# A change to a kernel

A Trainium2 kernel in raw Bass. Each change is traced through the code before it is run; then its result is given, and at the end why.

## The inputs

From the reference program:

~~~python
D_MODEL = 1024
BATCH = 1
SEQ = 512
DEPTH = 1
PLE_DIM = 256
D_MIX = D_MODEL
W_GRP = D_MIX // 4
N_HEADS_GRP = 4
HEAD_DIM = W_GRP // N_HEADS_GRP
GMLP_CHUNK = 128
RGLRU_CONV = 4
RGLRU_C = 8.0
HGRN_CHUNK = 64
POOL_WINDOWS = (2, 4, 8, 16)
D_FF = 2816
FFN_CONV = 3
EPS = 1e-6
COLS_A = 2 * W_GRP
COLS_B = 2 * W_GRP
COLS_C = 4 * W_GRP
COLS_D = W_GRP
OFF_B = COLS_A
OFF_C = OFF_B + COLS_B
OFF_D = OFF_C + COLS_C
D_PROJ = OFF_D + COLS_D
DEPTH_2 = 2
HEAD_DIM_2 = 64
ATTN_Q_HEADS = 8
ATTN_KV_HEADS = 2
ATTN_GROUP = ATTN_Q_HEADS // ATTN_KV_HEADS
ATTN_WIDTH = ATTN_Q_HEADS * HEAD_DIM_2
ATTN_KV_WIDTH = ATTN_KV_HEADS * HEAD_DIM_2
WINDOW = 128
ATTN_BLOCK = 128
RWKV_HEADS = 8
RWKV_WIDTH = RWKV_HEADS * HEAD_DIM_2
DECAY_LORA = 64
ICLR_LORA = 64
GATE_LORA = 128
RWKV_SIZES = (RWKV_WIDTH, RWKV_WIDTH, RWKV_WIDTH, DECAY_LORA, ICLR_LORA, GATE_LORA)
RWKV_COLS = sum(RWKV_SIZES)
RWKV_LN_EPS = 64e-5
RET_HEADS = 8
RET_WIDTH = RET_HEADS * HEAD_DIM_2
RET_CHUNK = 128
def setup_inputs(seed=0):
    out = dict(first_inputs(seed))
    for name, value in second_inputs(seed + 1).items():
        if name != "x":
            out[name + "_2"] = value
    return out
def setup_inputs(seed=0):
    import zlib
    import numpy as np
    out = dict(_drawn_inputs(seed))
    spreads = {}
    factors = {'a_ln_g': 8.0,
     'a_ln_b': 7.787,
     'b_ba': 8.0,
     'b_bx': 8.0,
     'c_norm_g': 5.286,
     'norm2_g': 2.71,
     'norm3_g': 26.327,
     'attn_q_norm_g_2': 8.0,
     'attn_k_norm_g_2': 8.0,
     'attn_sinks_2': 147.906,
     'rwkv_w2_2': 8.0,
     'rwkv_a0_2': 3.614,
     'rwkv_k_k_2': 7.183,
     'rwkv_k_a_2': 5.912,
     'rwkv_lnx_g_2': 6.065,
     'rwkv_lnx_b_2': 5.984,
     'norm2_g_2': 2.706}
    for name, (base, spread) in spreads.items():
        noise = np.random.default_rng([zlib.crc32(name.encode()), seed]).standard_normal(out[name].shape)
        drawn = base * np.exp(spread * noise) if base else spread * noise
        out[name] = jnp.asarray(drawn.astype(out[name].dtype))
    for name, factor in factors.items():
        out[name] = (out[name] * factor).astype(out[name].dtype)
    return out
~~~

## The kernel

This version passes the check below. Parts that the changes do not touch are left out, as marked.

~~~python
from contextlib import ExitStack
import numpy as np
import concourse.bass as bass
from concourse import mybir
F32, F32R, U32 = mybir.dt.float32, mybir.dt.float32r, mybir.dt.uint32
ACT, ALU = mybir.ActivationFunctionType, mybir.AluOpType
AX = mybir.AxisListType
P = 128
T = 512
NT = T // P
D = 1024
DC = D // P
LAYERS = 2
HD = 64
CH = 64
FFC = 2816 // P
# ... lines 17 to 20 left out
B1_IN, X_OUT, O_PAIRS, PE_PAIRS = 9, 4, 24, 8
# ... lines 22 to 28 left out
U_CW, U_CB, U_BA, U_BX, U_LAM, U_CN, U_DS, U_FW, U_FB = 0, 8, 10, 12, 14, 16, 18, 20, 20 + 3 * 2 * FFC
U_N = U_FB + 2 * FFC
def shape_constants():
# ... lines 32 to 53 left out
    row, col = (i % CH)[:, None], np.arange(CH)[None, :]
# ... lines 55 to 58 left out
    lev = [(i[:, None] // (2 * m) == i[None, :] // (2 * m)) & (i[:, None] % (2 * m) < m) & (i[None, :] % (2 * m) >= m)
           for m in (1, 2, 4, 8, 16, 32, 64)]
# ... lines 61 to 80 left out
def build(nc, dram, out):
    ctx = ExitStack()
    with ctx:
        at = [16512]
# ... lines 85 to 106 left out
        y_hi, _ = place("y_hi", (DC, T), F32R)
        y_lo, _ = place("y_lo", (DC, T), F32R)
        m1 = {}
# ... lines 110 to 113 left out
        def states(n):
            return z[:, 8 + n // 2, (n % 2) * 2 * P:(n % 2 + 1) * 2 * P]
        att, _ = place("att", (2, 2, 4, P))
        sml, _ = place("sml", (64,))
        assert at[0] <= 229376, at[0]
        at[0] = base
# ... lines 120 to 122 left out
        at[0] = base
        for name, shape in RETAT:
            K[name], _ = place(name, shape)
        at[0] = max(end, at[0])
# ... lines 127 to 153 left out
        at[0] = scratch
# ... lines 155 to 162 left out
        at[0] = mixer
# ... lines 164 to 169 left out
        at[0] = mixer
# ... lines 171 to 174 left out
        at[0] = max(end_rt, at[0])
        an["k"], _ = place("an_k", (2, P + T))
        assert at[0] <= 229376, at[0]
        at[0] = mixer
# ... lines 179 to 182 left out
        bank = [ctx.enter_context(nc.psum_tensor(f"bank{s}", [P, T], F32)) for s in range(6)]
# ... lines 184 to 194 left out
        y_ready, x_in, squared = sem("y_ready"), [sem(f"x_in{c}") for c in range(DC)], sem("squared")
# ... lines 196 to 199 left out
        s1 = {n: sem("b1_" + n) for n in (
            "z", "vT", "iev", "act1", "vn", "wm", "sv", "conv", "ri", "sig", "la", "ea", "mlt", "scan", "hx", "rh", "hl", "qs", "lv",
            "ex", "qk", "sc", "scev", "sca", "free", "ed", "edx", "kh", "qe", "khT", "khv", "o", "kv", "st", "on", "os", "osq", "pool", "dwy", "sqr",
            "gel", "sil")}
# ... lines 204 to 277 left out
        def _(pool):
# ... lines 279 to 328 left out
            top, low, both = slice(0, HD), slice(HD, P), slice(0, P)
# ... lines 330 to 354 left out
            split_pair((4, 4), B1_IN + 3)
            split(X_OUT, (4, 4), B1_IN + X_OUT)
            I = ffn_split(B1_IN + 2 * X_OUT)
            split(PE_PAIRS, (DC, 2), I)
            with pool.Fori(0, LAYERS) as l:
# ... lines 360 to 362 left out
                for j in range(4):
                    high_part(0, I + 2 * j + 1, DC * P)
                    for lev in range(1, 6):
                        if lev == 3:
                            low_part(0, I + 2 * j + 1, DC * P)
                        elif lev == 4:
                            high_part(1, I + 2 * j + 1, DC * P)
                        elif lev == 5:
                            low_part(1, I + 2 * j + 1, DC * P)
                        if lev == 1:
                            pool.wait_ge(s2["scev"], l * 16 + 4 * j + 2)
                        elif lev > 2:
# ... lines 375 to 392 left out
        def _(pe):
# ... lines 394 to 398 left out
            def slot(s, I, a, chunks, early=False):
                hi, lo = a
                if early:
                    pe.wait_ge(w_half[s], I + 1)
                else:
                    pe.wait_ge(w_split[s], I + 2)
                pe.wait_ge(acc_free[s], I + 1)
                pe.sem_inc(pe_turn, 1)
                n = len(chunks)
                for m, v in ((0, hi), (0, lo), (1, hi)):
                    w = (w_hi, w_lo)[m]
                    if early and m == 1:
                        pe.wait_ge(w_split[s], I + 2)
                        pe.sem_inc(pe_turn, 1)
                    for k, c in enumerate(chunks):
                        last = mm(acc[s][:], w[:, s, k * P:(k + 1) * P], v[:, c, :], v is hi and m == 0 and k == 0, m == 1 and k == n - 1)
                    if v is lo:
                        last.then_inc(hi_done[s], 1)
                last.then_inc(slot_done[s], 1)
            def late(s, I, a, chunks, ready, count, order=None):
# ... lines 419 to 422 left out
                for i, k in enumerate(order or range(n)):
                    w, c = slice(k * P, (k + 1) * P), chunks[k]
                    pe.wait_ge(ready, count + i + 1)
# ... lines 426 to 431 left out
            def normed(pairs, I, count, stat):
                late(0, I, xg, full, xg_ready, count)
                stats(stat)
                slot(1, I, xg, full)
                slots(pairs - 1, I + 1, xg, full)
# ... lines 437 to 441 left out
            def hid_slots(I, n, count, ahead=0):
                if not ahead:
                    late(0, I, hid, range(n), hid_ready, count)
                    slot(1, I, hid, range(n))
                else:
                    pe.wait_ge(w_split[0], I + 2)
                    pe.wait_ge(acc_free[0], I + 1)
                    for k in range(n - 1):
                        pe.wait_ge(hid_ready, count + k + 1)
# ... lines 451 to 455 left out
                    pe.wait_ge(hid_ready, count + n)
# ... lines 457 to 464 left out
            def slots(pairs, I0, a, chunks):
                with pe.Fori(0, pairs) as i:
                    for s in range(2):
                        slot(s, I0 + i, a, chunks)
            xg, hid, yy, em = (xg_hi, xg_lo), (hid_hi, hid_lo), (y_hi, y_lo), (emb_hi, emb_lo)
            y1, y2, four = (y1_hi, y1_lo), (y2_hi, y2_lo), range(4)
            full = range(DC)
            def stats(count):
                pe.wait_ge(sumsq_ready, count)
                pe.sem_inc(pe_turn, 1)
                mm(bank[5][:], K["ones"][:], sumsq[:], True, True).then_inc(stat_ready, 1)
            def feed_forward(I, hid0, xg0, stat, ahead=0):
                for k, n in enumerate(PARTS):
                    if k == 0:
                        normed(n, I, xg0, stat)
                    else:
                        slots(n, I, xg, full)
# ... lines 482 to 487 left out
            late(0, 0, xg, full, xg_ready, 0)
            stats(1)
            slot(1, 0, xg, full)
            def pair(i):
                for s in range(2):
                    slot(s, i, xg, full)
# ... lines 494 to 503 left out
            for k, name in enumerate(("wa", "wx")):
                for j in range(2):
                    last = mm(bank[2 + 2 * k + j][:], K[name][:, j, :], m1["ta"][:, j, :], True, True)
            last.then_inc(s1["ri"], 1)
            pair(3)
            slot(0, 4, xg, full)
            pe.wait_ge(s1["z"], 4)
            transposed(0, m1["tg"])
            slot(1, 4, xg, full)
# ... lines 513 to 515 left out
            vtok = z[:, 14:16, :].rearrange("p a b -> p (a b)").rearrange("p (n c) -> p n c", n=NT)
            for j in range(2):
                for n in range(NT):
                    for p in range(2):
                        h = 2 * j + p
                        last = mm(bank[j][p * HD:(p + 1) * HD, n * P:(n + 1) * P], vtok[:, n, h * HD:(h + 1) * HD],
# ... lines 522 to 534 stand in the diff
                        pe.wait_ge(s1["gel"], 1)
                    for tile in range(2):
                        for j in range(2):
                            for p in range(2):
                                sl = slice((2 * half + tile) * P, (2 * half + tile + 1) * P)
                                r = slice(p * HD, (p + 1) * HD)
                                kk, qq = (m1[("tc", "th")[lev % 2]], m1[("tb", "tg")[lev % 2]]) if lev < 7 else (m1["te"], z[:, 6:8, :])
                                last = mm(bank[2 * (count % 2) + p][:, (2 * tile + j) * P:(2 * tile + j + 1) * P],
                                          kk[r, j, sl], qq[r, j, sl], True, True)
                    last.then_inc(s1["sc"], 1)
                    count += 1
                if lev == 0:
# ... lines 547 to 554 stand in the diff
                    for n in range(NT - 1):
                        for j in range(2):
                            o = bank[4 + n // 2][:, (2 * (n % 2) + j) * P:(2 * (n % 2) + j + 1) * P]
                            last = nc.tensor.transpose(o, z[:, 8 + j, n * P:(n + 1) * P], K["ident"][:])
                    last.then_inc(s1["khT"], 1)
                if lev == KV_LEV:
                    pe.wait_ge(s1["khv"], 1)
                    for n in range(NT - 1):
                        for j in range(2):
# ... lines 564 to 582 stand in the diff
                        h = 2 * j + p
                        last = mm(bank[4 + j][p * HD:(p + 1) * HD, n * P:(n + 1) * P], itok[:, n, h * HD:(h + 1) * HD],
                                  att[:, n // 2, p, 2 * (n % 2) + j, :], False, True, True)
                last.then_inc(s1["os"], 1)
            pe.wait_ge(s1["pool"], 1)
# ... lines 588 to 594 stand in the diff
            slot(1, B1_IN + 3, yy, four)
            rest = range(4, DC)
            late(0, B1_IN + X_OUT, yy, rest, y_ready, 4, (2, 3, 0, 1))
            slot(1, B1_IN + X_OUT, yy, rest)
            slots(X_OUT - 1, B1_IN + X_OUT + 1, yy, rest)
            I = feed_forward(B1_IN + 2 * X_OUT, 0, DC, 2, 10)
            late(0, I, xg, full, xg_ready, 2 * DC)
            stats(3)
            slot(1, I, em, range(2))
            with pe.Fori(1, PE_PAIRS) as i:
                slot(0, I + i, xg, full, early=True)
                slot(1, I + i, em, range(2), early=True)
            stats(4)
            with pe.Fori(0, LAYERS) as l:
# ... lines 609 to 628 left out
                both = [(0, 0), (1, 1), (0, 1), (1, 0)]
# ... lines 630 to 633 left out
                def col(n):
                    return slice(n * CH, (n + 1) * CH)
# ... lines 636 to 640 left out
                def sums(j, k):
# ... lines 642 to 644 left out
                    to, frm, at = bank[k // 2], rw[("sq", "bon")[k // 2]], slice(k % 2 * 2 * P, (k % 2 + 1) * 2 * P)
                    last = head_sums(to[:, at], frm[:, at])
# ... lines 647 to 652 left out
                def rwkv_pair(j):
# ... lines 654 to 677 left out
                    for n in range(NT):
                        for p, c in both:
# ... lines 680 to 685 left out
                    for n in range(NT):
                        for p, c in both:
# ... lines 688 to 696 left out
                    for lev in range(1, 6):
# ... lines 698 to 703 left out
                        for n in range(NT):
                            for p, c in corners:
                                last = mm(bank[1 + p][other(p, c), col(n)], rw["TL"][half[c], lev % 2, p, n, :], X[half[c], p, n, :], True, True)
                        last.then_inc(s2["y"], 2)
                        if lev == 2:
                            fill(3)
                            after("scev", j, 4, 4)
                            for n in range(NT):
                                for p, c in corners:
                                    last = mm(bank[(5, 0)[p]][other(p, c), col(n)],
                                              SCK[half[c], p, n, 0, :], rw["tokV"][half[c], n, half[p]], True, True)
                            last.then_inc(s2["w"], 1)
                        elif lev == 3 and j < 3:
# ... lines 717 to 723 left out
                        for n in range(NT):
                            for p, c in corners:
                                h = other(p, c)
                                last = mm(bank[3 + p][half[c], col(n)], Y[h, p, n, :], G[h, p, n, :], True, True)
# ... lines 728 to 739 left out
                    for n in range(NT):
                        for p, c in both:
# ... lines 742 to 744 left out
                    for n in range(NT):
                        for p, c in both:
                            mm(bank[2 + c][half[p], col(n)], SCB[half[c], p, n, 2, :], AU[half[c], p, n, 1, :], n == 0, False, True)
                    for n in range(NT):
                        for p, c in both:
                            last = mm(bank[2 + c][half[p], col(n)], rw["tokK"][half[c], n, half[p]], rw["tokV"][half[c], n, half[p]],
                                      False, True, True)
                    last.then_inc(s2["dd"], 1)
                    for n in range(NT):
                        for p, c in both:
                            mm(bank[4 + c][half[p], col(n)], AU[half[c], p, n, 1, :], SCB[half[c], p, n, 1, :], n == 0, False, True)
                    for n in range(NT):
                        for p, c in both:
                            last = mm(bank[4 + c][half[p], col(n)], rw["tokV"][half[c], n, half[p]], SCK[half[c], p, n, 1, :],
# ... lines 759 to 855 left out
                for n in range(NT):
# ... lines 857 to 891 left out
                    slot(0, F + 1, xg, full)
# ... lines 893 to 900 left out
                    slot(1, F + 1, y1, four)
                I = O + 2 * NT
                for n in range(NT):
                    F = I + 2 * n
                    slot(0, F, xg, full)
# ... lines 906 to 908 left out
                    slot(1, F, y2, four)
                    slot(0, F + 1, xg, full)
# ... lines 911 to 917 left out
                    slot(1, F + 1, y2, four)
# ... lines 919 to 931 left out
                slot(0, I, xg, full)
                pe.wait_ge(s4["done"], l * NT + NT)
                pe.sem_inc(pe_turn, 1)
                slot(1, I, y1, four)
                with pe.Fori(1, DC) as j:
                    slot(0, I + j, xg, full)
                    slot(1, I + j, y1, four)
# ... lines 939 to 943 left out
        def _(dve):
# ... lines 945 to 947 left out
            def tt(o, a, b, op=ALU.mult):
                return v.tensor_tensor(o, a, b, op)
            def done(s, I):
                dve.wait_ge(slot_done[s], I + 2)
            def splitted(hi, lo, src):
                v.tensor_copy(hi, src)
                dve.drain()
                return tt(lo, src, bits(hi), ALU.subtract)
# ... lines 956 to 985 left out
            def hidden(j, gate, val, h=None):
# ... lines 987 to 989 left out
                splitted(hid_hi[:, j, :], hid_lo[:, j, :], h).then_inc(hid_ready, 1)
# ... lines 991 to 1019 left out
            ms(m1["td"][:])
            ms(att[:])
            dve.wait_ge(first_in, load_wait * len(FIRST))
            def take(i, s, dst):
                scaled(s, i, dst[:, s, :]).then_inc(acc_free[s], 1)
                if s == 1:
                    dve.drain()
                    dve.sem_inc(s1["z"], 1)
            for s in range(2):
                take(0, s, z[:, 2:4, :])
# ... lines 1030 to 1032 left out
            def col(k):
                return vec[:, k:k + 1]
            for j in range(2):
                v.tensor_copy(m1["td"][:, j, 16:], z[:, 2 + j, :])
            dve.drain()
            for j in range(2):
                v.tensor_scalar(m1["ta"][:, j, :], m1["td"][:, j, 16:16 + T], col(U_CW + 4 * j + 3), col(U_CB + j), ALU.mult, ALU.add)
            dve.drain()
            for k in range(3):
                for j in range(2):
                    v.scalar_tensor_tensor(m1["ta"][:, j, :], m1["td"][:, j, 13 + k:13 + k + T], col(U_CW + 4 * j + k),
                                           m1["ta"][:, j, :], ALU.mult, ALU.add)
                dve.drain()
                if k == 0:
                    take(1, 0, z[:, 4:6, :])
            dve.sem_inc(s1["conv"], 1)
            lam, lp = vec[:, U_LAM:U_LAM + 2], [sml[:, 8 + 2 * k:10 + 2 * k] for k in range(8)]
            v.tensor_scalar(lp[0], lam, -1.0, 0.0, ALU.mult, ALU.max)
            v.tensor_scalar(lp[1], lam, -1.0, None, ALU.mult)
            dve.drain()
            tt(lp[1], lp[1], lam, ALU.min)
            dve.drain()
# ... lines 1055 to 1060 stand in the diff
            v.reciprocal(lp[3], lp[3])
            dve.drain()
            tt(lp[3], lp[3], lp[2])
            dve.drain()
            tt(lp[4], lp[3], lp[3])
# ... lines 1066 to 1069 left out
                dve.drain()
                v.tensor_scalar(lp[5], lp[5], 1.0 / k, None, ALU.add)
                dve.drain()
            tt(lp[5], lp[5], lp[3])
            dve.drain()
# ... lines 1075 to 1083 stand in the diff
            tt(m1["ta"][:], m1["ta"][:], z[:, 16:18, :])
            dve.drain()
            dve.sem_inc(s1["mlt"], 1)
            take(3, 0, m1["tg"])
            dve.wait_ge(s1["sil"], 1)
            v.scalar_tensor_tensor(m1["th"][:], zf, 0.0, m1["tf"][:], ALU.min, ALU.subtract)
            take(3, 1, m1["tg"])
            lf = m1["td"][:, :, 0:T]
            for j in range(2):
                v.tensor_tensor_scan(lf[:, j, :], K["reset128"][:], m1["th"][:, j, :], 0.0, ALU.mult, ALU.add)
            dve.drain()
            dve.sem_inc(s1["free"], 1)
            def decays(lev):
                m, e = 1 << lev, m1[("tf", "ta")[lev % 2]]
# ... lines 1098 to 1102 left out
            def decayed(lev):
                m, e, k = 1 << lev, m1[("tf", "ta")[lev % 2]], lev % 2
                for second, dst, src in ((1, ("tb", "tg")[k], z[:, 6:8, :]), (0, ("tc", "th")[k], m1["te"][:])):
# ... lines 1106 to 1110 left out
            def chosen(lev):
                for half in range(2):
# ... lines 1113 to 1116 left out
                    dve.sem_inc(s1["scev"], 1)
            def added(tiles):
# ... lines 1119 to 1122 left out
                for n in tiles:
                    for j in range(2):
                        for p in range(2):
                            r, c = slice(p * HD, (p + 1) * HD), slice(j * P + p * HD, j * P + (p + 1) * HD)
                            new = bank[4 + n // 2][r, (n % 2) * 2 * P + c.start:(n % 2) * 2 * P + c.stop]
                            if n == 0:
                                v.tensor_copy(states(n)[r, c], new)
                            else:
                                v.scalar_tensor_tensor(states(n)[r, c], states(n - 1)[r, c], sml[r, 56 + 4 * j + n:57 + 4 * j + n], new,
# ... lines 1132 to 1139 stand in the diff
            take(4, 0, z[:, 0:2, :])
            dve.wait_ge(s1["scan"], 1)
            tt(m1["tb"][:], m1["tb"][:], z[:, 16:18, :])
            dve.drain()
            dve.sem_inc(s1["hx"], 1)
            dve.wait_ge(s1["act1"], 2)
            st = sml[:, 24:48].rearrange("p (n c) -> p n c", n=NT)
            ag = sml[:, 48:56].rearrange("p (n c) -> p n c", n=NT)
# ... lines 1148 to 1154 left out
            take(4, 1, z[:, 0:2, :])
            dve.wait_ge(s1["sqr"], 1)
            for n in range(NT):
                v.tensor_scalar(vtok[:, n, :], vtok[:, n, :], ag[:, n, 0:1], sml[:, n:n + 1], ALU.subtract, ALU.mult)
# ... lines 1159 to 1164 left out
            take(5, 0, z[:, 6:8, :])
            dve.wait_ge(s1["rh"], 1)
            tt(m1["ta"][:], m1["ta"][:], m1["tb"][:])
            dve.drain()
            for j in range(2):
                v.tensor_tensor_scan(m1["tb"][:, j, :], m1["tc"][:, j, :], m1["ta"][:, j, :], 0.0, ALU.mult, ALU.add)
# ... lines 1171 to 1180 stand in the diff
                tt(r3(m1["tg"][:, j, :], NT), r3(bank[j][:], NT), mid(K["bs"][:, j, :], NT), ALU.add)
            dve.drain()
# ... lines 1183 to 1189 stand in the diff
                if lev == 1:
# ... lines 1191 to 1238 stand in the diff
            add_to_x(B1_IN + X_OUT, DC)
            norm_end(2)
            I, pre = B1_IN + 2 * X_OUT, 0
            fw = vec[:, U_FW:U_FW + 6 * FFC].rearrange("p (i s k) -> p i s k", s=2, k=3)
            fb = vec[:, U_FB:U_FB + 2 * FFC].rearrange("p (i s) -> p i s", s=2)
            for k, n in enumerate(PARTS):
                if k == 1:
                    dve.wait_ge(first_in, load_wait * (len(FIRST) + 1))
                    for j in range(2):
                        splitted(emb_hi[:, j, :], emb_lo[:, j, :], emb[:, j, :])
# ... lines 1249 to 1285 left out
            def squares(j, count):
                dve.wait_ge(hi_ready, 3 * DC + count)
                tt(sumsq[:], sumsq[:], bank[2 + j % 2][:], ALU.add)
                tt(sumsq_fin, sumsq_fin, bank[4 - 4 * (j % 2)][:], ALU.add)
            def low_half(c, count):
                dve.wait_ge(hi_ready, 3 * DC + count)
# ... lines 1292 to 1315 left out
            with dve.Fori(0, LAYERS) as l:
# ... lines 1317 to 1340 left out
                def decays(j, step):
# ... lines 1342 to 1347 left out
                    elif step == 2:
# ... lines 1349 to 1351 left out
                    elif step == 4:
# ... lines 1353 to 1356 left out
                    elif step == 5:
                        v.scalar_tensor_tensor(kp, kp, 1.0, zk, ALU.add, ALU.mult)
                        dve.drain()
                    elif step == 6:
# ... lines 1361 to 1376 left out
                def low(j):
# ... lines 1378 to 1397 left out
                def rwkv_pair(j):
                    F = I + 2 * j
                    def take(s, k):
                        scaled(s, F + k, z_rt[:, 4 * j + 2 * k + s, :]).then_inc(acc_free[s], 1)
                    def key_scores(p):
                        tt(rw["SCK"][:, p].rearrange("p n s t -> p n (s t)"), r3(bank[(5, 0)[p]][:], NT), mid(K["rwmask"][:], NT))
                        say("scev")
# ... lines 1405 to 1465 left out
                    v.tensor_copy(rw["S"][:, 1, :], bank[2][:, 0:HD])
# ... lines 1467 to 1476 left out
                        v.scalar_tensor_tensor(rw["S"][:, i + 1, :], rw["S"][:, i, :], rw["pc"][:, n, c:c + 1],
                                               bank[2 + c][:, n * HD:(n + 1) * HD], ALU.mult, ALU.add)
# ... lines 1479 to 1647 left out
                with dve.Fori(0, DC) as j:
# ... lines 1649 to 1652 left out
                    splitted(hid_hi[:, j, :], hid_lo[:, j, :], ffn["h"][:]).then_inc(hid_ready, 1)
# ... lines 1654 to 1662 left out
        def _(act):
            def fn(o, i, f, **kw):
                return nc.scalar.activation(o, i, f, **kw)
            def rsqrt(o, sums, n, eps=None):
                if eps is None:
                    fn(o, sums, ACT.Ln)
                else:
                    fn(o, sums, ACT.Ln, scale=1.0 / n, bias=K["eps"][:, eps:eps + 1])
                act.drain()
                return fn(o, o, ACT.Exp, scale=-0.5)
            LOG_EXP, EXP_TANH, SIGMOID, SILU, GELU, SQRT = (
                "natural_log_exp_and_others", "exp_and_others", "sigmoid_and_others", "silu_and_others",
                "gelu_apprx_tanh_and_others", "sqrt_and_others")
            def table(name):
                nc.scalar.preload_act_table_set(name)
            def roots(count, load=True):
                if load:
                    table(LOG_EXP)
                act.wait_ge(stat_ready, count)
                act.sem_inc(act_turn, 1)
                rsqrt(rstd[:], bank[5][:], D, 0).then_inc(root_ready, 1)
            def high_halves(added, gain):
                table(LOG_EXP)
                for j in range(DC):
# ... lines 1687 to 1689 left out
                    fn(bank[j % 2][:], x[:, j, :], ACT.Identity, scale=g)
                    fn(xg_hi[:, j, :], x[:, j, :], ACT.Identity, scale=g)
                    fn(bank[2 + j % 2][:], x[:, j, :], ACT.Square).then_inc(hi_ready, 1)
            def gates(n, pre0, f, name, src="t"):
                table(name)
# ... lines 1695 to 1698 left out
            table(LOG_EXP)
            act.wait_ge(keep_in, load_wait * (len(KEEP) - 1))
            for c in range(DC):
# ... lines 1702 to 1704 left out
                fn(xg_hi[:, c, :], x[:, c, :], ACT.Identity, scale=K["gains"][:, G_N1, c:c + 1])
                fn(bank[c % 4][:], x[:, c, :], ACT.Square).then_inc(hi_ready, 1)
# ... lines 1707 to 1710 left out
            lp = [sml[:, 8 + 2 * k:10 + 2 * k] for k in range(8)]
            act.wait_ge(s1["la"], 1)
            fn(lp[2], lp[1], ACT.Exp).then_inc(s1["ea"], 1)
            table(GELU)
            act.wait_ge(s1["z"], 2)
            fn(z[:, 4:6, :], z[:, 4:6, :], ACT.Gelu_apprx_tanh).then_inc(s1["act1"], 1)
            table(SIGMOID)
            act.wait_ge(s1["ri"], 1)
            for j in range(2):
                fn(z[:, 2 + j, :], bank[2 + j][:], ACT.Sigmoid, bias=vec[:, U_BA + j:U_BA + j + 1])
            for j in range(2):
                last = fn(z[:, 16 + j, :], bank[4 + j][:], ACT.Sigmoid, bias=vec[:, U_BX + j:U_BX + j + 1])
            last.then_inc(s1["sig"], 1)
            act.wait_ge(s1["z"], 3)
            fn(m1["te"][:], z[:, 8:10, :], ACT.Sigmoid, scale=-1.0)
            table(LOG_EXP)
            fn(m1["tf"][:], z[:, 8:10, :], ACT.Abs)
            act.drain()
            fn(m1["tf"][:], m1["tf"][:], ACT.Exp, scale=-1.0)
            act.drain()
            fn(m1["tf"][:], m1["tf"][:], ACT.Ln, bias=1.0).then_inc(s1["sil"], 1)
            table(EXP_TANH)
            act.wait_ge(s1["mlt"], 1)
            fn(m1["tc"][:], z[:, 2:4, :], ACT.Exp, scale=-1.0)
            fn(m1["tb"][:], z[:, 2:4, :], ACT.Tanh)
            table(LOG_EXP)
            act.drain()
            inv = z[:, 16:18, :]
            fn(inv, m1["tb"][:], ACT.Ln, bias=1.0)
            act.drain()
            fn(inv, inv, ACT.Exp, scale=-1.0).then_inc(s1["scan"], 1)
            def decay(lev):
                act.wait_ge(s1["ex"], lev + 1)
                e = m1[("tf", "ta")[lev % 2]]
                fn(e[:], e[:], ACT.Abs)
                act.drain()
                fn(e[:], e[:], ACT.Exp, scale=-1.0).then_inc(s1["hl"], 1)
            decay(0)
            table(GELU)
# ... lines 1750 to 1753 left out
            table(LOG_EXP)
            act.wait_ge(s1["lv"], 1)
            ag = sml[:, 48:56].rearrange("p (n c) -> p n c", n=NT)
            rsqrt(sml[:, 0:4], ag[:, :, 1], 1, 0).then_inc(s1["sqr"], 1)
            table(SQRT)
            act.wait_ge(s1["hx"], 1)
            fn(m1["tb"][:], m1["tb"][:], ACT.Sqrt, scale=2.0).then_inc(s1["rh"], 1)
            table(GELU)
            act.wait_ge(s1["z"], 5)
            fn(z[:, 0:2, :], z[:, 0:2, :], ACT.Gelu_apprx_tanh).then_inc(s1["act1"], 1)
            table(SILU)
            act.wait_ge(s1["z"], 6)
            fn(z[:, 6:8, :], z[:, 6:8, :], ACT.Silu).then_inc(s1["qs"], 1)
            table(LOG_EXP)
            decay(1)
            decay(2)
            act.wait_ge(s1["vT"], 2)
            for b in range(2):
                last = fn(z[:, 16 + b, :], bank[4 + b][:], ACT.Copy)
            last.then_inc(s1["iev"], 1)
            decay(3)
            decay(4)
            act.wait_ge(s1["ed"], 1)
            fn(z[:, 8:10, :], z[:, 8:10, :], ACT.Exp)
            fn(z[:, 14:16, :], m1["td"][:, :, 0:T], ACT.Exp)
# ... lines 1779 to 1796 stand in the diff
                    for p in range(2):
# ... lines 1798 to 1809 stand in the diff
            high_halves(DC, G_N3)
            roots(3, False)
            table(SIGMOID)
            def finished(j):
                act.wait_ge(x_ready, 2 * DC + j + 1)
                fn(bank[2 + j % 2][:], x[:, j, :], ACT.Square)
                fn(bank[4 - 4 * (j % 2)][:], x[:, j, :], ACT.Square, scale=K["gains"][:, G_FIN, j:j + 1])
                fn(x[:, j, :], x[:, j, :], ACT.Identity, scale=K["gains"][:, G_FIN, j:j + 1]).then_inc(hi_ready, 1)
            def high_half(c):
                fn(xg_hi[:, c, :], x[:, c, :], ACT.Identity, scale=K["gains"][:, G_L, c:c + 1]).then_inc(hi_ready, 1)
# ... lines 1820 to 1834 left out
            with act.Fori(0, LAYERS) as l:
                roots(2 * l + 5)
                table(SIGMOID)
# ... lines 1838 to 1847 left out
                def sigmoids(j):
                    after("wa", j, 1, 1)
                    fn(rw["eM"][:], bank[0][:], ACT.Sigmoid, bias=vcol(V_W0 + j))
                    fn(rw["a"][:], bank[5][:], ACT.Sigmoid, bias=vcol(V_A0 + j)).then_inc(s2["sig"], 1)
                def keys(j):
                    fn(rw["kk"][:], z_rw[:, 4 + j, :], ACT.Identity, scale=vcol(V_KK + j))
                    fn(rw["sq"][:], z_rw[:, 4 + j, :], ACT.Square, scale=vcol(V_KK + j)).then_inc(s2["kks"], 1)
                def exponentials(j):
                    after("L", j, 1, 1)
                    fn(rw["AR"][:, :, 0, :], r3(rw["eM"][:], NT), ACT.Exp, scale=-DECAY)
                    act.drain()
                    fn(rw["eM"][:], rw["Lr"][:], ACT.Exp, scale=DECAY)
                def to_end(j):
                    for i in range(8):
                        at = slice(i * CH, (i + 1) * CH)
                        fn(rw["Dl"][:, at], rw["Lr"][:, at], ACT.Exp, scale=DECAY, bias=rw["end"][:, i:i + 1])
                def swapped(p, src):
                    G = rw["G"][:, p].rearrange("p n t -> p (n t)")
                    if p == 0:
                        last = fn(G, src, ACT.Copy)
                    else:
                        for c in range(2):
                            last = fn(G[(1 - c) * HD:(2 - c) * HD, :], src[c * HD:(c + 1) * HD, :], ACT.Copy)
                    last.then_inc(s2["gev"], 1)
                def read_out(j):
                    after("yo", j, 1, 1)
                    y = z_rw[:, 4 + j, :].rearrange("p (n c t) -> p n c t", n=NT, c=2)
                    for c in range(2):
                        fn(y[:, :, c, :], r3(bank[4 + c][:, 0:T // 2], NT), ACT.Copy)
                def spread(j):
                    act.drain()
                    fn(rw["Lr"][:], z_rw[:, 4 + j, :], ACT.Square).then_inc(s2["ysq"], 1)
                    after("yvar", j, 1, 1)
                    rsqrt(rw["Lr"][:], bank[3][:], HD, 1).then_inc(s2["yroot"], 1)
                def rwkv_pair(j):
                    if j > 0:
                        read_out(j - 1)
                    fn(rw["AR"][:, :, 1, :], r3(rw["Lr"][:], NT), ACT.Exp, scale=-DECAY).then_inc(s2["exp"], 1)
# ... lines 1886 to 1890 left out
                    fn(rw["tokV"][:].rearrange("p n e -> p (n e)"), bank[0][:], ACT.Copy)
                    fn(rw["tokK"][:].rearrange("p n e -> p (n e)"), bank[5][:], ACT.Copy).then_inc(s2["tok"], 1)
                    after("tr", j, 2, 2)
                    fn(rw["AW"][:, :, 0, 0, :], r3(bank[2][:], NT)[:, :, 0:HD], ACT.Copy)
                    for c in range(2):
                        fn(rw["AW"][(1 - c) * HD:(2 - c) * HD, :, 1, 0, :], r3(bank[2][c * HD:(c + 1) * HD, :], NT)[:, :, HD:P], ACT.Copy)
                    for p in range(2):
                        last = fn(rw["SCB"][:, p, :, 2, :], r3(bank[1][:], NT)[:, :, p * HD:(p + 1) * HD], ACT.Copy)
# ... lines 1899 to 1901 left out
                    if j < 3:
                        table(SIGMOID)
                    for lev in range(1, 6):
# ... lines 1905 to 1912 left out
                        if lev == 2:
                            after("w", j, 1, 1)
                            for p in range(2):
                                last = fn(rw["AW"][:, :, p, 1, :], r3(bank[(5, 0)[p]][:, 0:T // 2], NT), ACT.Copy)
                            last.then_inc(s2["wev"], 1)
                        elif lev == 3 and j < 3:
                            table(LOG_EXP)
                    after("au", j, 1, 1)
                    fn(rw["AU"][:, 0].rearrange("p n s t -> p (n s t)"), bank[0][:], ACT.Copy).then_inc(s2["auev"], 1)
                    after("tq", j, 1, 1)
                    for c in range(2):
                        last = fn(rw["T"][:, :, c, :], r3(bank[c][:], NT)[:, :, HD:P], ACT.Copy)
# ... lines 1925 to 1933 left out
                table(LOG_EXP)
# ... lines 1935 to 1944 left out
                def root_of(count, pairs):
                    act.wait_ge(s4["ss"], AT_PAIRS * l + count)
                    act.sem_inc(act_turn, 1)
                    for o, b in pairs:
                        fn(o, bank[b][:], ACT.Ln, scale=1.0 / HD, bias=K["eps"][:, 0:1])
                    act.drain()
                    for o, b in pairs:
                        last = fn(o, o, ACT.Exp, scale=-0.5)
# ... lines 1953 to 1956 left out
                fn(z_at[:, 5, :], bank[5][:], ACT.Copy).then_inc(s4["root"], 1)
                table(SILU)
# ... lines 1959 to 1963 left out
                for n in range(NT):
                    after(s3, "vT", n)
                    fn(rt["vt"][:], bank[5][:], ACT.Copy).then_inc(s3["vt"], 1)
                    if n > 0:
                        after(s3, "done", n - 1)
                    fn(rt["gs"][:], tile_of(z_rt, 8, 4, n), ACT.Silu).then_inc(s3["silu"], 1)
                    table(SIGMOID)
                    gate_sigmoid(2 * n)
                    table(LOG_EXP)
                    after(s3, "osum", n)
                    rsqrt(rt["sq"][:], r3(bank[4][:], 4), HD, 0).then_inc(s3["root"], 1)
                    table(SIGMOID)
                    after(s4, "kn", n)
                    for kv in range(2):
                        r, q, at_n = slice(kv * HD, (kv + 1) * HD), slice((1 - kv) * HD, (2 - kv) * HD), slice(n * P + P, n * P + 2 * P)
                        last = fn(an["k"][q, kv, at_n], an["k"][r, kv, at_n], ACT.Copy)
# ... lines 1980 to 2034 left out
def lay_out(a):
# ... lines 2036 to 2047 left out
    both = [c for j in range(FFC) for c in (j, FFC + j)]
    def ffn(name, up, down):
        pairs, at = slots(up, both), 0
# ... lines 2051 to 2070 left out
    for l in range(LAYERS):
        w = {k[:-2]: v[l] for k, v in a.items() if k.endswith("_2")}
        s = slots(w["w_in"]).reshape(-1, P, DC * P)
        def take(order):
            return s[np.asarray(order)].reshape(-1, 2, P, DC * P)
# ... lines 2076 to 2083 left out
        pairs, at = np.stack([gate, up], 1), 0
# ... lines 2085 to 2111 left out
~~~

## The check

Each version is built for the chip and then run in the instruction-level simulator with its race detector on. The run must end, and the outputs must be finite and agree with the reference within bounds. A version can fail by a data race, a semaphore race, a deadlock, NaN or inf, wrong values, a read of memory that it has not written, or a refusal by the build. The simulator fills memory that was never written with NaN and refuses most reads of bytes that still belong to an earlier tile.

## Change 1, to the kernel above

~~~diff
--- before.py
+++ after.py
@@ -522,13 +522,14 @@
                                   K["ws"][:, h, :], True, True)
             last.then_inc(s1["sv"], 1)
             pair(6)
+            slot(0, 7, xg, full)
             itok = z[:, 16:18, :].rearrange("p (s t) c -> p s (t c)", s=1)[:, 0, :].rearrange("p (n c) -> p n c", n=NT)
             count = 0
             for lev in range(8):
                 pe.wait_ge(s1["qk"], lev + 1)
                 for half in range(2):
-                    if count >= 12:
-                        pe.wait_ge(s1["sca"], count - 11)
+                    if count >= 10:
+                        pe.wait_ge(s1["sca"], count - 9)
                     elif count >= 2:
                         pe.wait_ge(s1["scev"], count - 1)
                     elif count == 0:
@@ -547,8 +548,8 @@
                     pe.wait_ge(s1["z"], 7)
                     pe.wait_ge(s1["sig"], 1)
                     transposed(4, m1["th"])
-                if lev < 4:
-                    slot(lev % 2, 7 + lev // 2, xg, full)
+                if lev < 3:
+                    slot((lev + 1) % 2, 7 + (lev + 1) // 2, xg, full)
                 if lev == KH_LEV:
                     pe.wait_ge(s1["kh"], 1)
                     pe.wait_ge(s1["iev"], 1)
@@ -564,19 +565,18 @@
                             last = mm(bank[4 + n // 2][:, (2 * (n % 2) + j) * P:(2 * (n % 2) + j + 1) * P], states(n)[:, j * P:(j + 1) * P],
                                       itok[:, n, j * P:(j + 1) * P], True, True)
                     last.then_inc(s1["kv"], 1)
-                if 4 <= lev < 7:
-                    if lev == 4:
+                if 3 <= lev < 7:
+                    if lev == 3:
                         pe.wait_ge(y_ready, 4)
-                    for s in range(2):
-                        slot(s, B1_IN + lev - 4, yy, four)
+                    for s in range(2 if lev < 6 else 1):
+                        slot(s, B1_IN + lev - 3, yy, four)
             pe.wait_ge(s1["st"], NT - 1)
             pe.wait_ge(s1["qe"], 1)
             for j in range(2):
                 for n in range(1, NT):
                     sl = slice(n * P, (n + 1) * P)
                     mm(bank[4 + j][:, sl], states(n - 1)[:, j * P:(j + 1) * P], z[:, 14 + j, sl], n == 1, False, True)
-            pe.wait_ge(s1["scev"], 12)
-            pe.wait_ge(s1["sca"], 4)
+            pe.wait_ge(s1["scev"], 10)
             for j in range(2):
                 for n in range(NT):
                     for p in range(2):
@@ -588,7 +588,6 @@
             for j in range(2):
                 last = mm(bank[2 + j][:], K["dw"][:, j, :], z[:, 12 + j, :], True, True)
             last.then_inc(s1["dwy"], 1)
-            slot(0, B1_IN + 3, yy, four)
             for j in range(2):
                 pe.wait_ge(s1["osq"], j + 1)
                 head_sums(bank[j][:], m1["ta"][:, j, :]).then_inc(s1["on"], 1)
@@ -1055,6 +1054,8 @@
             dve.sem_inc(s1["la"], 1)
             take(1, 1, z[:, 4:6, :])
             tt(K["ws"][:], K["ws"][:], mid(K["causal"][:], 4)).then_inc(s1["wm"], 1)
+            zf = z[:, 8:10, :]
+            take(2, 0, zf)
             dve.wait_ge(s1["ea"], 1)
             v.tensor_scalar(lp[3], lp[2], 2.0, None, ALU.add)
             dve.drain()
@@ -1075,9 +1076,7 @@
             v.scalar_tensor_tensor(lp[0], lp[5], 2.0, lp[0], ALU.mult, ALU.add)
             dve.drain()
             v.tensor_scalar(lp[0], lp[0], 8.0, None, ALU.mult)
-            zf = z[:, 8:10, :]
-            for s in range(2):
-                take(2, s, zf)
+            take(2, 1, zf)
             dve.wait_ge(s1["sig"], 1)
             for j in range(2):
                 v.tensor_scalar(z[:, 2 + j, :], z[:, 2 + j, :], lp[0][:, j:j + 1], None, ALU.mult)
@@ -1132,8 +1131,8 @@
                                                        ALU.mult, ALU.add)
                     dve.drain()
                     dve.sem_inc(s1["st"], 1)
-            def partial(i):
-                for s in range(2):
+            def partial(i, both=range(2)):
+                for s in both:
                     done(s, B1_IN + i)
                     tt(x[:, 2 * i + s, :], x[:, 2 * i + s, :], acc[s][:], ALU.add).then_inc(acc_free[s], 1)
             decays(0)
@@ -1171,10 +1170,8 @@
             dve.drain()
             decays(1)
             take(5, 1, z[:, 6:8, :])
-            tt(m1["tb"][:], m1["tb"][:], z[:, 4:6, :])
-            dve.drain()
-            for j in range(2):
-                splitted(y_hi[:, 2 + j, :], y_lo[:, 2 + j, :], m1["tb"][:, j, :])
+            tt(z[:, 4:6, :], m1["tb"][:], z[:, 4:6, :])
+            take(6, 0, m1["th"])
             dve.wait_ge(s1["act1"], 3)
             dve.wait_ge(s1["sv"], 1)
             for j in range(2):
@@ -1183,7 +1180,6 @@
             dve.sem_inc(s1["gel"], 1)
             tt(z[:, 0:2, :], m1["tg"][:], z[:, 0:2, :])
             dve.drain()
-            take(6, 0, m1["th"])
             dve.wait_ge(s1["qs"], 1)
             for lev in range(7):
                 dve.wait_ge(s1["hl"], lev + 1)
@@ -1191,48 +1187,41 @@
                     dve.wait_ge(s1["vT"], 2)
                 decayed(lev)
                 dve.sem_inc(s1["qk"], 2 if lev == 6 else 1)
-                if 0 < lev < 6:
+                if 0 < lev < 5:
                     chosen(lev - 1)
                 if lev == 0:
                     take(6, 1, m1["th"])
-                if lev < 5:
+                if lev < 3:
                     decays(lev + 2)
-                if lev in (1, 2):
-                    j = lev - 1
-                    splitted(y_hi[:, j, :], y_lo[:, j, :], z[:, j, :])
-                    dve.drain()
-                    dve.sem_inc(y_ready, 2)
-                    take(7, j, z[:, 10:12, :])
-                if lev in (3, 4):
-                    take(8, lev - 3, z[:, 12:14, :])
-                if lev == 5:
-                    partial(0)
+                    for j in ((2, 3), (0,), (1,))[lev]:
+                        splitted(y_hi[:, j, :], y_lo[:, j, :], z[:, (0, 1, 4, 5)[j], :])
+                        dve.drain()
+                        dve.sem_inc(y_ready, 1)
+                if lev < 2:
+                    take(7, lev, z[:, 10:12, :])
+                elif lev < 4:
+                    take(8, lev - 2, z[:, 12:14, :])
+                elif lev < 6:
+                    partial(lev - 4)
             added(range(NT - 1))
-            partial(1)
             partial(2)
-            dve.wait_ge(s1["sca"], 4)
+            partial(3, range(1))
+            dve.wait_ge(s1["sca"], 6)
             chosen(7)
             for j in range(2):
                 dve.wait_ge(s1["os"], j + 1)
-                v.tensor_copy(m1["tb"][:, j, :], bank[4 + j][:])
-                dve.drain()
-                tt(m1["ta"][:, j, :], m1["tb"][:, j, :], m1["tb"][:, j, :])
-                dve.drain()
-                dve.sem_inc(s1["osq"], 1)
+                v.scalar_tensor_tensor(m1["tb"][:, j, :], bank[4 + j][:], col(U_CN + j), z[:, 10 + j, :], ALU.mult, ALU.mult)
             dve.wait_ge(s1["dwy"], 1)
             for j in range(2):
                 v.tensor_scalar(m1["tg"][:, j, :], bank[2 + j][:], col(U_DS + j), None, ALU.mult)
             dve.drain()
             for j in range(2):
                 splitted(y_hi[:, 6 + j, :], y_lo[:, 6 + j, :], m1["tg"][:, j, :]).then_inc(y_ready, 1)
-            partial(3)
-            dve.wait_ge(s1["o"], 1)
-            tt(m1["tb"][:], m1["tb"][:], m1["ta"][:])
-            dve.drain()
+            partial(3, range(1, 2))
             for j in range(2):
-                v.scalar_tensor_tensor(m1["tb"][:, j, :], m1["tb"][:, j, :], col(U_CN + j), z[:, 10 + j, :], ALU.mult, ALU.mult)
-            dve.drain()
-            for j in range(2):
+                dve.wait_ge(s1["o"], j + 1)
+                tt(m1["tb"][:, j, :], m1["tb"][:, j, :], m1["ta"][:, j, :])
+                dve.drain()
                 splitted(y_hi[:, 4 + j, :], y_lo[:, 4 + j, :], m1["tb"][:, j, :]).then_inc(y_ready, 1)
             dve.drain()
             ms(ffn["pad"][:, :, 0:2])
@@ -1779,18 +1768,23 @@
             for j in range(2):
                 last = fn(sml[:, 56 + 4 * j:60 + 4 * j], r3(m1["td"][:, j, 0:T], NT)[:, :, P - 1], ACT.Exp)
             last.then_inc(s1["edx"], 1)
-            decay(5)
-            decay(6)
-            act.wait_ge(s1["khT"], 1)
-            for n in range(NT - 1):
-                last = fn(states(n), bank[4 + n // 2][:, (n % 2) * 2 * P:(n % 2 + 1) * 2 * P], ACT.Copy)
-            last.then_inc(s1["khv"], 1)
-            table(SILU)
-            act.wait_ge(s1["z"], 8)
-            fn(z[:, 10:12, :], z[:, 10:12, :], ACT.Silu)
-            for lev in (5, 6):
-                if lev == 5:
-                    act.wait_ge(s1["scev"], 10)
+            for lev, at in ((5, 8), (6, 24)):
+                m = 1 << lev
+                k = T // (2 * m)
+                low = [sml[:, at + k * j:at + k * (j + 1)] for j in range(2)]
+                mids = [m1["td"][:, j, 0:T].rearrange("p (b m) -> p b m", m=2 * m)[:, :, m - 1] for j in range(2)]
+                for j in range(2):
+                    fn(low[j], mids[j], ACT.Copy, scale=-1.0)
+                act.drain()
+                act.wait_ge(s1["qk"], lev - 1)
+                e = m1[("tf", "ta")[lev % 2]]
+                for j in range(2):
+                    for b in range(k):
+                        t0 = 2 * m * b
+                        fn(e[:, j, t0:t0 + m], m1["td"][:, j, t0:t0 + m], ACT.Exp, scale=-1.0, bias=m1["td"][:, j, t0 + m - 1:t0 + m])
+                        last = fn(e[:, j, t0 + m:t0 + 2 * m], m1["td"][:, j, t0 + m:t0 + 2 * m], ACT.Exp, bias=low[j][:, b:b + 1])
+                last.then_inc(s1["hl"], 1)
+            def corners_of(lev):
                 m = 1 << lev
                 for half in range(2):
                     act.wait_ge(s1["sc"], 2 * lev + half + 1)
@@ -1798,12 +1792,26 @@
                         for r in range(0, P, 2 * m):
                             last = fn(att[r:r + m, half, p, :, r + m:r + 2 * m], r3(bank[2 * half + p][r:r + m, :], 4)[:, :, r + m:r + 2 * m], ACT.Copy)
                     last.then_inc(s1["sca"], 1)
+            act.wait_ge(s1["scev"], 8)
+            corners_of(4)
+            act.wait_ge(s1["khT"], 1)
+            for n in range(NT - 1):
+                last = fn(states(n), bank[4 + n // 2][:, (n % 2) * 2 * P:(n % 2 + 1) * 2 * P], ACT.Copy)
+            last.then_inc(s1["khv"], 1)
+            corners_of(5)
+            table(SILU)
+            act.wait_ge(s1["z"], 8)
+            fn(z[:, 10:12, :], z[:, 10:12, :], ACT.Silu)
+            corners_of(6)
             table(LOG_EXP)
+            for j in range(2):
+                act.wait_ge(s1["os"], j + 1)
+                fn(m1["ta"][:, j, :], bank[4 + j][:], ACT.Square).then_inc(s1["osq"], 1)
             for j in range(2):
                 act.wait_ge(s1["on"], j + 1)
                 fn(m1["ta"][:, j, :], bank[j][:], ACT.Ln, scale=1.0 / HD, bias=K["eps"][:, 0:1])
-            act.drain()
-            fn(m1["ta"][:], m1["ta"][:], ACT.Exp, scale=-0.5).then_inc(s1["o"], 1)
+                act.drain()
+                fn(m1["ta"][:, j, :], m1["ta"][:, j, :], ACT.Exp, scale=-0.5).then_inc(s1["o"], 1)
             high_halves(0, G_N2)
             roots(2, False)
             gates(FFC, 0, ACT.Gelu_apprx_tanh, GELU, "cv")
~~~

### Trace

1. Hunks in order.
- PE: `slot(0, 7, ...)` moves before the level loop. The score waits switch from `scev` to `sca` at count 10. The input slots shift by one, and the `yy` slots start at lev 3. The tail waits for `scev` 10.
- DVE: `take(2, 0)` moves up. `partial` gains a slot argument. The product goes to `z[:, 4:6]`, and `take(6, 0)` into `th` moves up.
- DVE level loop: `chosen(4)` goes, `decays(5)` and `decays(6)` go, and the `y_ready` increments and partials are re-timed.
- DVE tail: `tb` is formed directly from banks 4 and 5, and `o` is awaited per j.
- ACT: levels 5 and 6 decays come from Exp with a bias, using `sml` 8..32. Corners now cover levels 4, 5, 6. Squares of banks 4 and 5 go into `ta`, with `osq` and `o` per j.

2. Slot order on PE. After `pair(6)` comes slot (0,7). Lev 0 gives (1,7), lev 1 (0,8), lev 2 (1,8), lev 3 to 5 both slots of 9, 10, 11, lev 6 (0,12). The retained `slot(1, B1_IN + 3, yy, four)` gives (1,12). Every index appears once, and the alternation is unchanged.

3. Can the early slots block? Slot (0,7) needs `acc_free[0]` 8, given by `take(6, 0)`. That take waits only for slot (0,6), which needs `take(5, 0)`. Slot (1,6) needs `take(5, 1)`, issued before. Slot (0,9) needs `take(8, 0)` at DVE lev 2. Slot (1,9) needs `take(8, 1)` at lev 3, behind `chosen(2)`, whose scores precede that PE slot. Slot (0,10) needs `partial(0)` at DVE lev 4. Slot (0,12) needs `partial(2)` after `added`, whose `kv` comes before that slot if `KV_LEV` is at most 6. No cycle shows.

4. `take(2, 0)` before `wait_ge(s1["ea"], 1)`: slot (0,2) needs `take(1, 0)`, already issued, and `la` and `wm` are raised before. The PE lines around pair 2 are left out. `z[:, 8]` has no printed earlier user, and `z` is still counted by `take(2, 1)`.

5. Score banks. Count c reuses the banks of c-2. Count 2 waits `scev` 1, and count 9 waits `scev` 8, which `chosen(0..3)` supplies with 8 increments. Count 10 waits `sca` 1 for the read of count 8, and count 15 waits `sca` 6 for count 13. ACT supplies 6 over three levels. `chosen(7)` brings `scev` to 10, matching the tail. The dropped `sca` wait is covered: PE met `sca` 6 at count 15, and DVE waits it before `chosen(7)`.

6. Writes to `att`. ACT waits `scev` 8 before `corners_of(4)`, so all DVE writes of levels 0 to 3 are finished. DVE waits `sca` 6 before writing again. For level 4, m = 16 and r = 0, 32, 64, 96; rows r..r+16, columns r+16..r+32 are the rectangles of `lev`. The starts sit on quadrant boundaries.

7. Does removing `chosen(4)` lose an ordering? `decayed(6)` rewrites `tb` and `tc`, read by PE's level 4 scores; `chosen(4)` used to wait for `sc` 10. At lev 5 DVE now runs `partial(1)`, whose `done(s, B1_IN + 1)` waits for slots PE issues after the level 4 scores. The Trainium skill's TensorE page says matmuls start and complete in program order, so those scores are complete. `decayed(5)` rewrites level 3 buffers after `chosen(3)`, whose scores `sc` 8 ends. Closed by `partial(lev - 4)`.

8. New decays. Level 5 writes `ta`, last read by `decayed(3)`; ACT waits `qk` 4, raised after it. Level 6 writes `tf`, last read by `decayed(4)`, with `qk` 5. DVE lev 5 waits `hl` 6 and lev 6 waits `hl` 7: five `decay` calls plus two increments. The `ex` count reaches 5, enough for `decay(4)`. Any Pool wait on `ex` is in left-out lines.

9. Values and space. At m = 32, k = 8, `low` uses `sml` 8..24; at m = 64, k = 4, it uses 24..32. The `lp` columns were last used before `mlt`, and `st` before `lv`, both awaited by ACT. First half: exp(L_mid - L_t); second half: exp(L_t - L_mid). L falls within each 128 block, so both exponents are at most zero, equal to the old exp(-|difference|). A drain separates `low` from its use as bias. `td` was written behind earlier waits.

10. ACT order against PE. The `khv` copies now follow `corners_of(4)`, which needs `sc` 10. If `KV_LEV` were 3 or less, PE would wait for `khv` before those scores; its value is left out. At 4 or above the scores precede the wait. `corners_of(5)` and `corners_of(6)` need PE levels 5 and 6, and PE counts 12 to 15 wait only for earlier `sca` values.

11. y halves. The product is in `z[:, 4:6]`, with drains before lev 0. Index tuple (0, 1, 4, 5) maps j = 2, 3 to rows 4, 5 and j = 0, 1 to 0, 1. Increments are 2, 1, 1, total 4 by lev 2; PE waits 4 at lev 3. The later order is y 6, 7, 4, 5, matching `(2, 3, 0, 1)`. `tb` is free for `decayed(0)`: its read on the same queue is followed by the drains before lev 0. `th` is read by the DVE scan before `take(6, 0)`, and by `transposed(4, ...)` before `vT` 2 releases `decayed(1)`. A Pool reader of `th` cannot be excluded from the printed lines.

12. Tail. `scalar_tensor_tensor` has one PSUM tensor, one SBUF tensor and a pointer scalar, which is legal. `z[:, 10:12]` is gated before `corners_of(6)`, and DVE has awaited `sca` 6. ACT's `ta` writes follow `os`, hence all DVE reads of `ta` at level 5. PE sums `ta[:, j]` after `osq` j+1; ACT overwrites it after `on` j+1; DVE reads it after `o` j+1. `partial(3, range(1, 2))` waits for slot (1,12), behind sums fed by ACT alone, so no cycle.

13. Can DVE and ACT meet in bank 4+j? Both wait only for `os` j+1, then both read it, and nothing orders them. No bytes are written, so it is no ordinary data race. The Trainium skill's PSUM page counts read against read on one bank and quadrant as a collision on silicon. Whether the check's simulator raises that for two reads is not shown. This suspicion stays open.

14. Weighing. The counts, rewritten buffers and values agree. The riskiest access is the paired read of banks 4 and 5 under `os`; it fails only if the detector counts two reads as a bank conflict. Next are the hidden `KV_LEV` and Pool waits. The lost wait of `chosen(4)` is restored by `partial(1)`. The forecast is a pass, with a bank conflict as the main alternative.

Verdict before the run: it passes the check (chance of passing: 72 in 100).

### Result

The version failed with a data race.

~~~text
PsumBankConflict: PSUM bank conflict (core 0): Activation READ(bank4) and the earlier DVE READ(bank4) both use PSUM bank 6, partitions 0-31, and nothing orders them: the earlier instruction is DVE instruction #178 and engine Activation is only synchronized with DVE instructions through #177.
Prior Instruction I-9068 : DVE TensorScalarPtr wait:S[b1_os]>=1 out=[dt.float32@m1_tb_80_set:[[1024, 128], [1, 512]]] in=[dt.float32@bank4_set:[[512, 128], [1, 512]], dt.float32@vec1_68_set+16:[[196, 128], [1, 1]], dt.float32@z_76_set+5120:[[9216, 128], [1, 512]]] op0=AluOpType.mult reverse0=False op1=AluOpType.mult reverse1=False apply_transpose=False is_tensor_scalar_addr=False is_scalar_tensor_tensor=True is_tensor_tensor_scan=False negate_second_output=False 
Current Instruction I-11989 : ACT Activation wait:S[b1_os]>=1 out=[dt.float32@m1_ta_79_set:[[1024, 128], [1, 512]]] in=[dt.float32@bank4_set:[[512, 128], [1, 512]], 0, 1, 0] func=ActivationFunctionType.Square  update:S[b1_osq]++1
~~~

## Trying a fix

Step 13 found it: under `b1_os` >= 1, DVE instruction #178, the TensorScalarPtr writing `tb`, and the ACT Square both read `bank4`, physical bank 6. ACT knows DVE only through #177. The repair orders each pair: DVE waits for `osq`, which the Square already raises.

~~~diff
--- before.py
+++ after.py
@@ -1211,4 +1211,5 @@
             for j in range(2):
                 dve.wait_ge(s1["os"], j + 1)
+                dve.wait_ge(s1["osq"], j + 1)
                 v.scalar_tensor_tensor(m1["tb"][:, j, :], bank[4 + j][:], col(U_CN + j), z[:, 10 + j, :], ALU.mult, ALU.mult)
             dve.wait_ge(s1["dwy"], 1)
~~~

For each j the Square completes before `osq` j + 1 lets DVE read that bank; bank 5 is covered too. ACT needs only `os` for its squares, and DVE has already run `chosen(7)`, which PE needs for `os`, so no cycle arises. The counts stay as they are, since `osq` gains only a reader. The remaining risk is a fault the first one hid, such as a left-out Pool access to `td`, `ta` or `th`. Chance of passing: 80 in 100.

The patched version passed the check.

The pass confirms that ordering the paired reads through `osq` removes the reported conflict; the patched version was not run on a chip. The patch cures the fault for both j: each DVE read now starts after ACT's Square of that bank. It gives up only the overlap of those two reads. The kept `os` wait is redundant, since `osq` j + 1 already implies `os` j + 1. The printed tail shows no other unordered pair of this kind.

## Why change 1 failed

The deciding rule is the Trainium skill's PSUM page: accesses by two engines to one bank and quadrant must be ordered, reads against reads included. Before the change DVE alone read these banks, through `tensor_copy`, and squared from SBUF, so the shared producer's signal was enough. A chip would be harmed when the reads overlap: the page measured ScalarE-read with VectorE-read raising the error on every execute of a test built to overlap them.

The trace in hindsight. Step 13 found the exact pair and said that "nothing orders them", then left it open because "Whether the check's simulator raises that for two reads is not shown". Step 14 forecast a pass over it.

The PSUM page already includes reads against reads. The check as printed names a data race and does not name bank conflicts; the result reports this conflict as a data race, so "No bytes are written, so it is no ordinary data race" did not clear the pair.

The missing edge was certain from the printed waits: `osq`, which ACT raises after its read, was awaited in the printed code only by PE. Step 14 did call this the riskiest access, but with that and the page's rule it should have forecast a failure.

Step 12 checked the DVE instruction's operand legality and the order of `ta`, but not who else reads its PSUM input. The patched version passed with that one edge added, so the deciding observation is the first half of step 13, which holds.

To carry over. When a change moves one of several uses of a PSUM result to another engine, look for semaphore waits that order the two readers against each other, directly or through a third engine; a shared wait on the TensorE producer alone does not order them, and unordered reads by two engines of one bank and quadrant are a conflict.
